# A change to a kernel

A Trainium2 kernel in Tile. Each change is traced through the code before it is run; then its result is given, and at the end why.

## The inputs

From the reference program:

~~~python
D_MODEL = 1024
BATCH = 1
SEQ = 512
DEPTH = 2
HEAD_DIM = 64
A_Q_HEADS = 8
A_KV_HEADS = 2
A_GROUP = A_Q_HEADS // A_KV_HEADS
A_WINDOW = 128
A_BLOCK = 128
B_HEADS = 8
GRID_W = 64
NA_KH = 8
NA_KW = 16
RET_HEADS = 8
RET_DK = D_MODEL // RET_HEADS
RET_DV = 2 * D_MODEL // RET_HEADS
RET_CHUNK = 128
D_FF = 4 * D_MODEL
N_EVEN = (DEPTH + 1) // 2
N_ODD = DEPTH // 2
EVEN_SPLITS = (A_Q_HEADS * HEAD_DIM, A_KV_HEADS * HEAD_DIM, A_KV_HEADS * HEAD_DIM,
               B_HEADS * HEAD_DIM, B_HEADS * HEAD_DIM, B_HEADS * HEAD_DIM)
EVEN_IN = sum(EVEN_SPLITS)
EVEN_MIX = (A_Q_HEADS + B_HEADS) * HEAD_DIM
ODD_SPLITS = (RET_HEADS * RET_DK, RET_HEADS * RET_DK, RET_HEADS * RET_DV, RET_HEADS * RET_DV)
ODD_IN = sum(ODD_SPLITS)
ODD_MIX = RET_HEADS * RET_DV
RMS_EPS = 1e-6
GN_EPS = 1e-5
kernel_name = 'hybrid_swa_natten_retention_encoder'
_drawn_inputs = setup_inputs
def setup_inputs(seed: int = 0) -> dict:
    key = jax.random.key(seed)
    ks = jax.random.split(key, 20)
    f32 = jnp.float32
    def nrm(k, shape, scale):
        return jax.random.normal(k, shape, f32) * scale
    def gain(k, shape):
        return 1.0 + 0.02 * jax.random.normal(k, shape, f32)
    hr = jnp.arange(RET_HEADS, dtype=f32)
    gamma = 1.0 - 2.0 ** (-5.0 - hr)
    base_logit = jnp.log(gamma) - jnp.log1p(-gamma)
    return {
        'x': nrm(ks[0], (BATCH, SEQ, D_MODEL), 1.0),
        'attn_norm_e': gain(ks[1], (N_EVEN, D_MODEL)),
        'w_in_e': nrm(ks[2], (N_EVEN, D_MODEL, EVEN_IN), D_MODEL ** -0.5),
        'q_norm_a': gain(ks[3], (N_EVEN, HEAD_DIM)),
        'k_norm_a': gain(ks[4], (N_EVEN, HEAD_DIM)),
        'sink_a': nrm(ks[5], (N_EVEN, A_Q_HEADS), 0.5),
        'q_norm_b': gain(ks[6], (N_EVEN, HEAD_DIM)),
        'k_norm_b': gain(ks[7], (N_EVEN, HEAD_DIM)),
        'rpb_b': nrm(ks[8], (N_EVEN, B_HEADS, 2 * NA_KH - 1, 2 * NA_KW - 1), 0.02),
        'w_out_e': nrm(ks[9], (N_EVEN, EVEN_MIX, D_MODEL), EVEN_MIX ** -0.5),
        'ret_norm_o': gain(ks[10], (N_ODD, D_MODEL)),
        'w_in_o': nrm(ks[11], (N_ODD, D_MODEL, ODD_IN), D_MODEL ** -0.5),
        'decay_fwd_o': base_logit[None] + nrm(ks[12], (N_ODD, RET_HEADS), 0.05),
        'decay_bwd_o': base_logit[None] + nrm(ks[13], (N_ODD, RET_HEADS), 0.05),
        'ret_gn_o': gain(ks[14], (N_ODD, ODD_MIX)),
        'w_out_o': nrm(ks[15], (N_ODD, ODD_MIX, D_MODEL), ODD_MIX ** -0.5),
        'mlp_norm': gain(ks[16], (DEPTH, D_MODEL)),
        'w_mlp_in': nrm(ks[17], (DEPTH, D_MODEL, D_FF), D_MODEL ** -0.5),
        'w_mlp_out': nrm(ks[18], (DEPTH, D_FF, D_MODEL), D_FF ** -0.5),
    }
def setup_inputs(seed=0):
    import zlib
    import numpy as np
    out = dict(_drawn_inputs(seed))
    spreads = {}
    factors = {'attn_norm_e': 6.672,
     'q_norm_a': 8.0,
     'k_norm_a': 8.0,
     'sink_a': 8.0,
     'q_norm_b': 8.0,
     'k_norm_b': 8.0,
     'rpb_b': 8.0,
     'ret_norm_o': 3.334,
     'ret_gn_o': 22.415,
     'mlp_norm': 7.427}
    for name, (base, spread) in spreads.items():
        noise = np.random.default_rng([zlib.crc32(name.encode()), seed]).standard_normal(out[name].shape)
        drawn = base * np.exp(spread * noise) if base else spread * noise
        out[name] = __import__('jax').numpy.asarray(drawn.astype(out[name].dtype))
    for name, factor in factors.items():
        out[name] = (out[name] * factor).astype(out[name].dtype)
    return out
~~~

## The kernel

This version passes the check below. Parts that the changes do not touch are left out, as marked.

~~~python
from contextlib import ExitStack
import numpy as np
import concourse.bass as bass
import concourse.tile as tile
from concourse import mybir
from concourse._compat import with_exitstack
F32 = mybir.dt.float32
F32R = mybir.dt.float32r
AF = mybir.ActivationFunctionType
ALU = mybir.AluOpType
PSUM = bass.MemoryType.PSUM
DRAM = bass.MemoryType.DRAM
P = 128
S = 512
D = 1024
KT = D // P
DFF = 4096
NB = S // P
HD = 64
RMS_EPS = 1e-6
GN_EPS = 1e-5
BIG = 1e30
V_ATTN, V_RET, V_MLP, V_GN, V_QA, V_KA, V_QB, V_KB = 0, 8, 16, 32, 48, 49, 50, 51
N_VEC = 52
@with_exitstack
def hybrid_encoder_kernel(
# ... lines 27 to 29 left out
    w_in_e: bass.AP,
    w_out_e: bass.AP,
    w_in_o: bass.AP,
    w_out_o: bass.AP,
    w1: bass.AP,
    w2: bass.AP,
    vecs: bass.AP,
# ... lines 37 to 43 left out
):
    nc = tc.nc
    mm = nc.tensor.matmul
    act = nc.scalar.activation
    V = nc.vector
    G = nc.gpsimd
    consts = ctx.enter_context(tc.tile_pool(name="consts", bufs=1))
    resid = ctx.enter_context(tc.tile_pool(name="resid", bufs=1))
    wpool = ctx.enter_context(tc.tile_pool(name="wpool", bufs=2))
# ... lines 53 to 59 stand in the diff
        return psum.tile([P, 512], F32, tag="aux", bufs=1, name="aux")
    def tacc():
# ... lines 62 to 75 stand in the diff
        c = h if h < 2 else h + 2
        G.memset(isl[:, c : c + 1], 2.0 ** (h + 1))
    gv = consts.tile([P, N_VEC], F32, name="gv")
    pv = aux()
    nc.tensor.transpose(pv[:, :N_VEC], vraw, ident[:N_VEC, :N_VEC])
    V.tensor_copy(gv, pv[:, :N_VEC])
    gq = consts.tile([P, 2], F32, name="gq")
    V.tensor_scalar(gq[:, 0:1], gv[:, V_QA : V_QA + 1], -0.125, None, op0=ALU.mult)
    V.tensor_scalar(gq[:, 1:2], gv[:, V_QB : V_QB + 1], -0.125, None, op0=ALU.mult)
    nsink = consts.tile([P, 8], F32, name="nsink")
    V.tensor_scalar(nsink, hb[:, 0:8], -1.0, None, op0=ALU.mult)
    def rsqrt_small(dst, v, n, pool):
        l = pool.tile([P, n], F32, tag=f"rq_l{n}", bufs=2, name="rq_l")
        act(l, v, AF.Ln)
        r0 = pool.tile([P, n], F32, tag=f"rq_r{n}", bufs=2, name="rq_r")
        act(r0, l, AF.Exp, scale=-0.5)
        t = pool.tile([P, n], F32, tag=f"rq_t{n}", bufs=2, name="rq_t")
        V.tensor_tensor(t, v, r0, op=ALU.mult)
        V.tensor_tensor(t, t, r0, op=ALU.mult)
        V.scalar_tensor_tensor(t, t, 3.0, r0, op0=ALU.subtract, op1=ALU.mult)
        V.tensor_scalar(dst, t, -0.5, None, op0=ALU.mult)
    def load_w(srcs, kc):
        raw = wpool.tile([P, 1024], F32, tag="wraw", bufs=3, name="wraw")
        cols = 1024 // kc
        rv = raw[:].rearrange("p (k c) -> p k c", k=kc)
        c = 0
        for s in srcs:
            n = s.shape[-1]
            nc.sync.dma_start(rv[:, :, c : c + n], s.rearrange("(k p) c -> p k c", p=P))
            c += n
        used = raw[:] if c == cols else rv[:, :, :c]
        hi = wpool.tile([P, 1024], F32R, tag="whi", bufs=2, name="whi")
        lo = wpool.tile([P, 1024], F32R, tag="wlo", bufs=2, name="wlo")
        hv = hi[:].rearrange("p (k c) -> p k c", k=kc)
# ... lines 110 to 137 stand in the diff
                    lh = xh[:, t * P : (t + 1) * P]
                    ll = xl[:, t * P : (t + 1) * P]
                    o = ps[t][:, :ncols]
                    mm(o, lh, hi[:, k, :ncols], start=kb + k == 0, stop=False)
                    mm(o, lh, lo[:, k, :ncols], start=False, stop=False)
                    mm(o, ll, hi[:, k, :ncols], start=False, stop=kb + k == KT - 1)
        if mid is not None:
            mid()
        for t in range(NB):
            evac(t, ps[t])
    xT = [resid.tile([P, S], F32, tag=f"xT{d}", name=f"xT{d}") for d in range(KT)]
    def new_xg():
        return [
            (
                resid.tile([P, S], F32R, tag=f"xh{d}", name=f"xh{d}"),
                resid.tile([P, S], F32R, tag=f"xl{d}", name=f"xl{d}"),
            )
            for d in range(KT)
        ]
    def split_gain(dst, src, gain):
        h, l = dst
        act(h, src, AF.Copy, scale=gain)
        V.scalar_tensor_tensor(l, src, gain, h.bitcast(F32), op0=ALU.mult, op1=ALU.subtract)
    class Norm:
        def __init__(self, vec):
            self.vec = vec
            self.xg = new_xg()
            self.sum = stat.tile([P, S], F32, tag="sqsum", name="sqsum")
            self.n = 0
        def add(self, d):
            split_gain(self.xg[d], xT[d], gv[:, self.vec + d : self.vec + d + 1])
            if self.n == 0:
                act(self.sum, xT[d], AF.Square)
            else:
                sq = stat.tile([P, S], F32, tag="sq", bufs=2, name="sq")
                act(sq, xT[d], AF.Square)
                V.tensor_tensor(self.sum, self.sum, sq, op=ALU.add)
            self.n += 1
        def rows(self):
            pb = aux()
            mm(pb, ones, self.sum, start=True, stop=True)
            v = stat.tile([P, S], F32, tag="sq", bufs=2, name="nv")
            V.tensor_scalar(v, pb, 1.0 / D, RMS_EPS, op0=ALU.mult, op1=ALU.add)
            r = stat.tile([P, S], F32, tag="rstd_b", name="rstd_b")
            t = stat.tile([P, S], F32, tag="sq", bufs=2, name="nt")
# ... lines 183 to 189 left out
        def cols(self):
            pc = aux()
            for t in range(NB):
                mm(
                    pc[:, 2 * t : 2 * t + 2],
                    self.sum[:, t * P : (t + 1) * P],
                    ones[:, 0:2],
# ... lines 197 to 200 left out
            V.tensor_scalar(v, pc[:, 0:8], 1.0 / D, RMS_EPS, op0=ALU.mult, op1=ALU.add)
# ... lines 202 to 204 left out
    def even_mixer(next_norm):
        es = ExitStack()
        pool = es.enter_context(tc.tile_pool(name="even", bufs=1))
        xg = new_xg()
        scr_v = [dram.tile([S, P], F32, name=f"scr_v{i}") for i in range(4)]
# ... lines 210 to 217 stand in the diff
            nc.sync.dma_start(
                slab, x[:, c * 256 : (c + 1) * 256].rearrange("(t p) c -> p t c", p=P)
# ... lines 220 to 236 stand in the diff
            ssq = pool.tile([P, 4, NB], F32, name="ssq")
            for c in range(4):
                for t in range(NB):
                    act(
                        mixa_f[:, t, :256],
                        slabs[c][:, t, :],
                        AF.Square,
                        accum_out=ssq[:, c, t : t + 1],
                    )
            V.tensor_tensor(ssq[:, 0:2], ssq[:, 0:2], ssq[:, 2:4], op=ALU.add)
            V.tensor_tensor(ssq[:, 0], ssq[:, 0], ssq[:, 1], op=ALU.add)
            v = pool.tile([P, NB], F32, name="ssv")
            V.tensor_scalar(v, ssq[:, 0], 1.0 / D, RMS_EPS, op0=ALU.mult, op1=ALU.add)
            rsqrt_small(rstd, v, NB, pool)
# ... lines 251 to 254 left out
        for r in range(8):
            G.dma_start(scr_b[r], rpb[:, 7 - r : 15 - r, :])
        scr_t = dram.tile([8, 16, 64, 48], F32, name="scr_t")
        for c in range(16):
            G.dma_start(
# ... lines 260 to 262 left out
        def qk_block(raw, nh, extra, parts, natural, t):
            qn = pool.tile([P, 4, 2, HD], F32, tag="qn", bufs=3, name="qn")
            r3 = raw.rearrange("p (h d) -> p h d", h=nh)
            act(qn[:, :nh, 1, :], r3, AF.Square)
            ss = pool.tile([P, 4], F32, tag="ss", bufs=3, name="ss")
            V.tensor_reduce(
                ss[:, :nh], qn[:, :nh, 1, :], axis=mybir.AxisListType.X, op=ALU.add
            )
            V.tensor_scalar(
                ss[:, :nh], ss[:, :nh], 1.0 / HD, RMS_EPS, op0=ALU.mult, op1=ALU.add
            )
            rs = pool.tile([P, 4], F32, tag="rs", bufs=3, name="rs")
            rsqrt_small(rs[:, :nh], ss[:, :nh], nh, pool)
# ... lines 276 to 283 stand in the diff
                v = dst.rearrange("p h (b s) -> p (h b) s", b=NB)
                return v[:, :, t * 32 : (t + 1) * 32]
            pt = tacc()
            for h in range(nh):
                o, idn = pt[:, h * P : (h + 1) * P], ident[:]
# ... lines 289 to 291 left out
                nc.tensor.transpose(o, qn[:, h].rearrange("p a d -> p (a d)"), idn)
            for i, (g, hi, lo) in enumerate(parts):
                p3 = pt[:, i * 256 : (i + 1) * 256].rearrange(
                    "p (a s) -> p a s", s=P if natural else 32
                )
                half = slice(HD, P) if lo is None else slice(0, P)
                act(place(hi), p3, AF.Copy, scale=g)
                V.scalar_tensor_tensor(
                    place(hi[half] if lo is None else lo),
                    p3[half],
                    g[half],
                    place(hi[half]).bitcast(F32),
                    op0=ALU.mult,
                    op1=ALU.subtract,
                )
        def raw_tile():
            return pool.tile([P, 384], F32, tag="raw", bufs=3, name="raw")
# ... lines 309 to 327 stand in the diff
            raw = raw_tile()
            act(raw, ps[:, :384], AF.Copy, scale=rstd[:, t : t + 1])
# ... lines 330 to 336 stand in the diff
                out=dst,
                in0=ps,
                in1=bias,
                op0=ALU.add,
                op1=ALU.min,
                scale=scale,
                scalar=init,
                accum_out=nm,
            )
            act(dst, dst, AF.Exp, bias=nm, scale=-1.0, accum_out=sm)
        def small(tag):
            return pool.tile([P, 4], F32, tag=tag, bufs=4, name=tag)
        def normalise(p, r, i):
            if i % 2:
                act(p, p, AF.Copy, scale=r)
            else:
                V.tensor_scalar(p, p, r, None, op0=ALU.mult)
        def p_tile():
            return pool.tile([P, 384], F32, tag="p", bufs=8, name="p")
        def pt_split(pt, n):
            h = pool.tile([P, 512], F32R, tag="pth", bufs=2, name="pth")
            l = pool.tile([P, 512], F32R, tag="ptl", bufs=2, name="ptl")
# ... lines 359 to 368 stand in the diff
            off = (k0 - n + 1) * P
            nm, sm, e = small("nm"), small("sm"), small("es")
            ptiles = []
            for g in range(4):
                h = kv * 4 + g
                ps = aux()
                q = q_a[h // 2][:, h % 2, n * P : (n + 1) * P]
                mm(ps[:, :nk], q, k_a[0][:, kv, k0 * P : k1 * P], start=True, stop=False)
                mm(ps[:, :nk], q, k_a[1][:, kv, k0 * P : k1 * P], start=False, stop=True)
                pt = p_tile()
                scores(
                    ps[:, :nk],
                    dist[:, off : off + nk],
# ... lines 382 to 384 left out
                    sm[:, g : g + 1],
                    pt[:, :nk],
                )
                ptiles.append(pt)
            V.tensor_tensor(e, nm, hb[:, kv * 4 : kv * 4 + 4], op=ALU.add)
            act(e, e, AF.Exp)
            V.tensor_tensor(sm, sm, e, op=ALU.add)
            V.reciprocal(sm, sm)
            for g in range(4):
                normalise(ptiles[g][:, :nk], sm[:, g : g + 1], g)
            o = oacc()
            for kb in range(k0, k1):
                tr = tacc()
                for g in range(4):
                    nc.tensor.transpose(
                        tr[:, g * P : (g + 1) * P],
                        ptiles[g][:, (kb - k0) * P : (kb - k0 + 1) * P],
# ... lines 402 to 421 stand in the diff
                self.q, self.k = qk_unit(), (qk_unit(), qk_unit())
                c = i * P
                def ev(t, ps):
                    raw = raw_tile()
                    act(raw, ps[:, :384], AF.Copy, scale=rstd[:, t : t + 1])
                    nc.sync.dma_start(scr_v[i][t * P : (t + 1) * P, :], raw[:, 256:384])
# ... lines 428 to 441 stand in the diff
                    scr_t[:, :, i * 16 : (i + 1) * 16, :].rearrange("r c q m -> (r c) (q m)"),
                )
            def attend(self):
                self.mixf = pool.tile([P, S], F32, tag="mixf", bufs=2, name="mixf")
                for hl in range(2):
                    self.head(hl)
            def head(self, hl):
                rv = self.rpb[:, hl].rearrange("p k (j c) -> p j k c", j=3)
                def bias(a, nj, j0):
                    nb = pool.tile([P, 384], F32, tag="nb", bufs=2, name="nb")
                    for j in range(nj):
                        sl = slice(a + j * P, a + (j + 1) * P)
                        G.tensor_tensor(
                            nb[:, j * P : (j + 1) * P].rearrange("p (k c) -> p k c", k=8),
                            mask[:, sl].rearrange("p (k c) -> p k c", k=8),
                            rv[:, j0 + j],
                            op=ALU.subtract,
                        )
                    return nb
                nm, sm = small("nm"), small("sm")
                ptiles = []
                for n in range(NB):
                    k0, k1 = max(n - 1, 0), min(n + 2, NB)
                    nk = (k1 - k0) * P
                    if n != 2:
                        nb = bias(*((0, 2, 1), (256, 3, 0), None, (640, 2, 0))[n])
                    ps = aux()
                    q = self.q[:, hl, n * P : (n + 1) * P]
                    ks = slice(k0 * P, k1 * P)
                    mm(ps[:, :nk], q, self.k[0][:, hl, ks], start=True, stop=False)
                    mm(ps[:, :nk], q, self.k[1][:, hl, ks], start=False, stop=True)
                    pt = p_tile()
                    scores(
                        ps[:, :nk],
                        nb[:, :nk],
# ... lines 477 to 479 left out
                        sm[:, n : n + 1],
                        pt[:, :nk],
                    )
                    ptiles.append((pt, k0, nk))
                V.reciprocal(sm, sm)
                for n in range(NB):
# ... lines 486 to 492 stand in the diff
                    for n in range(n0, n1):
                        pt, k0, _ = ptiles[n]
                        nc.tensor.transpose(
                            tr[:, (n - n0) * P : (n - n0 + 1) * P],
                            pt[:, (kb - k0) * P : (kb - k0 + 1) * P],
                            ident,
                        )
# ... lines 500 to 508 stand in the diff
                        kb == NB - 1,
# ... lines 510 to 520 stand in the diff
        pairs = [Pair(0), Pair(1)]
        pairs[0].attend()
        pairs.append(Pair(2))
        pairs[1].attend()
        pairs.append(Pair(3))
        mix = new_xg()
        for k in range(4):
            v_split(mix[k][0], mix[k][1], mixa_f[:, k, :])
        for i in range(4):
            if i > 1:
                pairs[i].attend()
            v_split(mix[4 + i][0], mix[4 + i][1], pairs[i].mixf)
        def ev_add(d0, final):
            def ev(m, ps):
                d = d0 + m
                V.tensor_tensor(xT[d], xT[d], ps, op=ALU.add)
                if final:
                    next_norm().add(d)
            return ev
        for d in range(0, KT, 2):
            proj_a(w_out_e, 0, 4, d * P, mix[:4], ev_add(d, False))
# ... lines 542 to 548 stand in the diff
                hid = [
                    (
                        pool.tile([P, S], F32R, tag=f"hh{k}", name="hh"),
                        pool.tile([P, S], F32R, tag=f"hl{k}", name="hl"),
                    )
                    for k in range(8)
                ]
                for c in range(4):
                    def ev(m, ps):
                        hh, hl = hid[2 * c + m]
                        t = pool.tile([P, S], F32, tag="t", bufs=2, name="t")
                        V.scalar_tensor_tensor(t, ps, 0.0, rb, op0=ALU.max, op1=ALU.mult)
                        h = pool.tile([P, S], F32, tag="h", bufs=2, name="h")
                        act(h, t, AF.Square)
                        nc.scalar.copy(hh, h)
                        V.tensor_tensor(hl, h, hh.bitcast(F32), op=ALU.subtract)
                    if rb is None:
                        rb = norm.rows()
                    proj_a(w1[layer], 0, 8, q * 1024 + c * 256, norm.xg, ev)
                for d0 in range(0, KT, 2):
                    def ev2(m, ps):
                        d = d0 + m
# ... lines 571 to 577 stand in the diff
        dx = hb[:, 8:24]
        n = 16
        lg = pool.tile([P, n], F32, name="lg")
        u = pool.tile([P, n], F32, name="ls_u")
        s2 = pool.tile([P, n], F32, name="ls_s2")
        pl = pool.tile([P, n], F32, name="ls_p")
        V.tensor_scalar(u, dx, -1.0, None, op0=ALU.mult)
        V.tensor_tensor(u, u, dx, op=ALU.min)
        act(u, u, AF.Exp)
        V.tensor_scalar(s2, u, 2.0, None, op0=ALU.add)
        V.reciprocal(s2, s2)
        V.tensor_tensor(u, u, s2, op=ALU.mult)
        V.tensor_tensor(s2, u, u, op=ALU.mult)
        V.tensor_scalar(pl, s2, 1.0 / 17, 1.0 / 15, op0=ALU.mult, op1=ALU.add)
        for c in (13, 11, 9, 7, 5, 3, 1):
            V.tensor_tensor(pl, pl, s2, op=ALU.mult)
            V.tensor_scalar(pl, pl, 1.0 / c, None, op0=ALU.add)
        V.tensor_tensor(pl, pl, u, op=ALU.mult)
        V.tensor_scalar(u, dx, 0.0, None, op0=ALU.min)
# ... lines 597 to 602 stand in the diff
        rc = norm.cols()
        xg = norm.xg
        def half(tag, bufs):
            return pool.tile([P, S], F32R, tag=tag, bufs=bufs, name=tag)
        def split(src, tag, bufs):
            h = half(tag + "h", bufs)
            l = half(tag + "l", bufs)
            nc.scalar.copy(h, src)
            V.tensor_tensor(l, src, h.bitcast(F32), op=ALU.subtract)
# ... lines 612 to 668 stand in the diff
                    t = tmp()
                    o0 = 384 - jb * P
                    V.tensor_tensor(t, ps, strip[:, o0 : o0 + S], op=ALU.mult)
                    at.append(split(t, "at", 5))
# ... lines 673 to 727 stand in the diff
        def get():
            if name not in norms:
                norms[name] = Norm(vec)
            return norms[name]
        return get
    n_mlp0, n_odd, n_mlp1 = lazy("m0", V_MLP), lazy("odd", V_RET), lazy("m1", V_MLP + 8)
    even_mixer(n_mlp0)
# ... lines 735 to 754 stand in the diff
    rel = np.arange(3 * P)[None, :] - P - q[:, None]
    dist = np.where(np.abs(rel) <= P, np.abs(rel), BIG).astype(np.float32)
    parts = []
    for cb, js in ((0, (0, 1)), (1, (-1, 0, 1)), (3, (-1, 0))):
        qc = cb * 16 + q % 16
        start = np.clip(qc - 8, 0, 48)
        for j in js:
            kc = (cb + j) * 16 + q % 16
            ok = (kc[None, :] >= start[:, None]) & (kc[None, :] < start[:, None] + 16)
            parts.append(np.where(ok, 0.0, BIG).astype(np.float32))
    mask = np.concatenate(parts, axis=1)
    delta = (np.arange(896)[None, :] - 384 - q[:, None]).astype(np.float32)
    return ident, dist, mask, delta
def kernel(**inputs):
    import concourse.bacc as bacc
    from concourse.bass_utils import run_bass_kernel_spmd
    a = {k: np.asarray(v) for k, v in inputs.items()}
    assert all(v.dtype == np.float32 for v in a.values())
    ident, dist, mask, delta = _constants()
    two = lambda v: np.concatenate([v.reshape(1, HD)] * 2, axis=1)
    vecs = np.concatenate(
# ... lines 776 to 822 left out
~~~

## The check

Each version is built for the chip and then run in the instruction-level simulator with its race detector on. The run must end, and the outputs must be finite and agree with the reference within bounds. A version can fail by a data race, a semaphore race, a deadlock, NaN or inf, wrong values, a read of memory that it has not written, or a refusal by the build. The simulator fills memory that was never written with NaN and refuses most reads of bytes that still belong to an earlier tile. Tile gives a tile its slot at its first write; tiles of one tag take their slots in the order in which the code first writes them, while other ready work may be reordered; a deadlock over slots is found when the kernel is built.

## Change 1, to the kernel above

~~~diff
--- before.py
+++ after.py
@@ -53,7 +53,6 @@
     stat = ctx.enter_context(tc.tile_pool(name="stat", bufs=1))
     psum = ctx.enter_context(tc.tile_pool(name="psum", bufs=1, space=PSUM))
     dram = ctx.enter_context(tc.tile_pool(name="dram", bufs=1, space=DRAM))
-    nc.scalar.preload_act_table_set("natural_log_exp_and_others")
     def acc():
         return psum.tile([P, 512], F32, tag="acc", bufs=4, name="acc")
     def aux():
@@ -62,14 +61,17 @@
         return psum.tile([P, 512], F32, tag="tacc", bufs=2, name="tacc")
     def oacc():
         return psum.tile([P, 512], F32, tag="oacc", bufs=1, name="oacc")
+    vraw = consts.tile([N_VEC, P], F32, name="vraw")
+    nc.scalar.dma_start(vraw, vecs)
     ident = consts.tile([P, P], F32, name="ident")
     nc.scalar.dma_start(ident, ident_d)
-    vraw = consts.tile([N_VEC, P], F32, name="vraw")
-    nc.scalar.dma_start(vraw, vecs)
+    nc.scalar.preload_act_table_set("natural_log_exp_and_others")
     hb = consts.tile([P, 24], F32, name="hb")
     nc.scalar.dma_start(hb, heads.partition_broadcast(P))
     ones = consts.tile([P, P], F32, name="ones")
     G.memset(ones, 1.0)
+    ones_r = consts.tile([P, P], F32R, name="ones_r")
+    V.tensor_copy(ones_r, ones)
     isl = consts.tile([P, 10], F32, name="isl")
     G.memset(isl[:, 2:4], 1.0)
     for h in range(8):
@@ -110,28 +112,44 @@
         lv = lo[:].rearrange("p (k c) -> p k c", k=kc)
         hu = hi[:] if c == cols else hv[:, :, :c]
         lu = lo[:] if c == cols else lv[:, :, :c]
-        nc.scalar.copy(hu, used)
-        V.tensor_tensor(lu, used, hu.bitcast(F32), op=ALU.subtract)
+        with tc.high_priority(60):
+            nc.scalar.copy(hu, used)
+            V.tensor_tensor(lu, used, hu.bitcast(F32), op=ALU.subtract)
         return hv, lv
-    def proj_a(w, r0, nk, c0, xs, evac):
+    def proj_a(w, r0, nk, c0, xs, evac, serial=False):
         ps = [acc(), acc()]
-        for kb in range(0, nk, 4):
-            hi, lo = load_w([w[r0 + kb * P : r0 + (kb + 4) * P, c0 : c0 + 256]], 4)
-            for k in range(4):
-                xh, xl = xs[kb + k]
-                for m in range(2):
-                    cs = slice(m * P, (m + 1) * P)
-                    st = kb + k == 0
-                    mm(ps[m], hi[:, k, cs], xh, start=st, stop=False)
-                    mm(ps[m], hi[:, k, cs], xl, start=False, stop=False)
-                    mm(ps[m], lo[:, k, cs], xh, start=False, stop=kb + k == nk - 1)
-        for m in range(2):
-            evac(m, ps[m])
-    def proj_b(srcs, ncols, xs, evac, mid=None):
+        chunks = {}
+        def weights(kb):
+            if kb not in chunks:
+                rows = slice(r0 + kb * P, r0 + (kb + 4) * P)
+                chunks[kb] = load_w([w[rows, c0 : c0 + 256]], 4)
+            return chunks[kb]
+        ks = range(nk)
+        if serial:
+            order = [(k, m) for m in range(2) for k in ks]
+        else:
+            order = [(k, m) for k in ks for m in range(2)]
+        for k, m in order:
+            hi, lo = weights(k - k % 4)
+            xh, xl = xs[k]
+            cs = slice(m * P, (m + 1) * P)
+            mm(ps[m], hi[:, k % 4, cs], xh, start=k == 0, stop=False)
+            mm(ps[m], hi[:, k % 4, cs], xl, start=False, stop=False)
+            mm(ps[m], lo[:, k % 4, cs], xh, start=False, stop=k == nk - 1)
+            if k == nk - 1 and serial:
+                evac(m, ps[m])
+        if not serial:
+            for m in range(2):
+                evac(m, ps[m])
+    def proj_b(srcs, ncols, xs, evac, pre=None, post=None, mid=None):
         ps = [acc() for _ in range(NB)]
         kc = 1024 // 512
         for kb in range(0, KT, kc):
+            if pre is not None:
+                pre(kb)
             hi, lo = load_w([s[kb * P : (kb + kc) * P, :] for s in srcs], kc)
+            if post is not None:
+                post(kb)
             for t in range(NB):
                 for k in range(kc):
                     xh, xl = xs[kb + k]
@@ -210,8 +228,10 @@
         scr_b = dram.tile([8, 8, 8, 64], F32, name="scr_b")
         def qk_unit(dtype=F32R):
             return pool.tile([P, 2, S], dtype, tag="qk", bufs=12, name="qk")
-        slabs = []
-        for c in range(4):
+        slabs, held = [], {}
+        banks = [tacc, tacc, aux, oacc]
+        def load_x(d0):
+            c = d0 // 2
             slab = qk_unit(F32)[:].rearrange("p a b -> p (a b)").rearrange(
                 "p (t c) -> p t c", t=NB
             )
@@ -220,17 +240,17 @@
             )
             slabs.append(slab)
             for m in range(2):
-                d = 2 * c + m
-                pt = tacc() if d % 2 else acc()
+                d = d0 + m
+                pt = banks[d % 4]()
                 for t in range(NB):
                     nc.tensor.transpose(
                         pt[:, t * P : (t + 1) * P], slab[:, t, m * P : (m + 1) * P], ident
                     )
                 split_gain(xg[d], pt, gv[:, V_ATTN + d : V_ATTN + d + 1])
-                if d % 2:
-                    nc.scalar.copy(xT[d], pt)
-                else:
-                    V.tensor_copy(xT[d], pt)
+                held[d] = pt
+        def keep_x(d0):
+            nc.scalar.copy(xT[d0], held[d0])
+            V.tensor_copy(xT[d0 + 1], held[d0 + 1])
         mixa_f = pool.tile([P, 4, S], F32, name="mixa_f")
         rstd = pool.tile([P, NB], F32, name="rstd")
         def token_norms():
@@ -276,8 +296,8 @@
             if extra is not None:
                 V.tensor_tensor(rs[:, :nh], rs[:, :nh], extra, op=ALU.mult)
             rb3 = rs[:, :nh].unsqueeze(2).to_broadcast([P, nh, HD])
-            V.tensor_tensor(qn[:, :nh, 0, :], r3, rb3, op=ALU.mult)
-            G.tensor_tensor(qn[:, :nh, 1, :], r3, rb3, op=ALU.mult)
+            for a in range(2):
+                G.tensor_tensor(qn[:, :nh, a, :], r3, rb3, op=ALU.mult)
             def place(dst):
                 if natural:
                     return dst[:, :, t * P : (t + 1) * P]
@@ -309,19 +329,21 @@
         def v_split(h, l, raw):
             nc.scalar.copy(h, raw)
             V.tensor_tensor(l, raw, h.bitcast(F32), op=ALU.subtract)
-        def v_tiles():
-            return [
-                pool.tile([P, NB, P], F32R, tag=tag, bufs=4, name=tag) for tag in ("vh", "vl")
-            ]
+        def v_tile():
+            return pool.tile([P, NB, 2, 2, HD], F32R, tag="v", bufs=4, name="v")
         k_a = (qk_unit(), qk_unit())
         q_a = [qk_unit() for _ in range(4)]
-        va_h, va_l = v_tiles()
+        va = v_tile()
         gqa, gka = gq[:, 0:1], gv[:, V_KA : V_KA + 1]
         gqb, gkb = gq[:, 1:2], gv[:, V_KB : V_KB + 1]
         def ev_a0(t, ps):
             raw = raw_tile()
             act(raw, ps[:, :384], AF.Copy, scale=rstd[:, t : t + 1])
-            v_split(va_h[:, t, :], va_l[:, t, :], raw[:, 256:384])
+            v_split(
+                va[:, t, :, 0, :],
+                va[:, t, :, 1, :],
+                raw[:, 256:384].rearrange("p (h d) -> p h d", h=2),
+            )
             parts = [(gqa, q_a[0], None), (gka, *k_a)]
             qk_block(raw[:, :256], 4, isl[:, 0:4], parts, True, t)
         def ev_a1(t, ps):
@@ -330,7 +352,7 @@
             parts = [(gqa, q_a[1], None), (gqa, q_a[2], None)]
             qk_block(raw[:, :256], 4, isl[:, 4:8], parts, True, t)
             qk_block(raw[:, 256:], 2, isl[:, 8:10], [(gqa, q_a[3], None)], True, t)
-        proj_b([w_in_e[:, 0:128], w_in_e[:, 512:768]], 384, xg, ev_a0, token_norms)
+        proj_b([w_in_e[:, 0:128], w_in_e[:, 512:768]], 384, xg, ev_a0, load_x, keep_x, token_norms)
         proj_b([w_in_e[:, 128:512]], 384, xg, ev_a1)
         def scores(ps, bias, scale, init, nm, sm, dst):
             V.tensor_tensor_reduce(
@@ -359,10 +381,13 @@
             nc.scalar.copy(h[:, :n], pt[:, :n])
             V.tensor_tensor(l[:, :n], pt[:, :n], h[:, :n].bitcast(F32), op=ALU.subtract)
             return h, l
-        def pv_mm(o, vh, vl, ph, pl, start, stop):
-            mm(o, vh, ph, start=start, stop=False, skip_group_check=True)
-            mm(o, vh, pl, start=False, stop=False, skip_group_check=True)
-            mm(o, vl, ph, start=False, stop=stop, skip_group_check=True)
+        def pv_mm(o, v, ph, pl, start, stop):
+            v = v.rearrange("p a d -> p (a d)")
+            mm(o, v, ph, start=start, stop=False, skip_group_check=True)
+            mm(o, v, pl, start=False, stop=stop, skip_group_check=True)
+        def o_sum(dst, e, lo, hi):
+            nc.scalar.copy(dst, lo if e == 0 else hi)
+            V.tensor_tensor(dst, hi if e == 0 else lo, dst, op=ALU.add)
         def window_group(kv, n):
             k0, k1 = max(n - 1, 0), min(n + 2, NB)
             nk = (k1 - k0) * P
@@ -402,20 +427,16 @@
                         ident,
                     )
                 ph, pl = pt_split(tr, 512)
-                vs = slice(kv * HD, (kv + 1) * HD)
-                pv_mm(
-                    o[:HD, :],
-                    va_h[:, kb, vs],
-                    va_l[:, kb, vs],
-                    ph,
-                    pl,
-                    kb == k0,
-                    kb == k1 - 1,
+                pv_mm(o, va[:, kb, kv], ph, pl, kb == k0, kb == k1 - 1)
+            o4 = o[:].rearrange("p (k e q) -> p k e q", k=2, e=2)
+            ts = slice(n * P, (n + 1) * P)
+            for e in range(2):
+                o_sum(
+                    mixa_f[e * HD : (e + 1) * HD, 2 * kv : 2 * kv + 2, ts],
+                    e,
+                    o4[HD:P, :, e, :],
+                    o4[:HD, :, e, :],
                 )
-            o4 = o[:HD, :].rearrange("p (k e q) -> p k e q", k=2, e=2)
-            ts = slice(n * P, (n + 1) * P)
-            nc.scalar.copy(mixa_f[:HD, 2 * kv : 2 * kv + 2, ts], o4[:, :, 0, :])
-            V.tensor_copy(mixa_f[HD:P, 2 * kv : 2 * kv + 2, ts], o4[:, :, 1, :])
         class Pair:
             def __init__(self, i):
                 self.i = i
@@ -428,14 +449,15 @@
                     parts = [(gqb, self.q, None), (gkb, *self.k)]
                     qk_block(raw[:, :256], 4, None, parts, False, t)
                 proj_b([w_in_e[:, b + c : b + c + P] for b in (768, 1280, 1792)], 384, xg, ev)
-                self.vh, self.vl = v_tiles()
+                self.v = v_tile()
                 vp = pool.tile([P, NB, P], F32, tag="vp", bufs=1, name="vp")
                 for r in range(8):
                     nc.sync.dma_start(
                         vp[r * 16 : (r + 1) * 16],
                         scr_v[i][r * 64 : (r + 1) * 64, :].rearrange("(b c) f -> c b f", c=16),
                     )
-                v_split(self.vh, self.vl, vp)
+                vv = self.v[:].rearrange("p b h a d -> p (b h) a d")
+                v_split(vv[:, :, 0], vv[:, :, 1], vp[:].rearrange("p b (h d) -> p (b h) d", h=2))
                 self.rpb = pool.tile([P, 2, 8, 48], F32, tag="rpbt", bufs=1, name="rpbt")
                 nc.sync.dma_start(
                     self.rpb[:].rearrange("p h k m -> p (h k m)"),
@@ -486,7 +508,6 @@
                     pt, _, nk = ptiles[n]
                     normalise(pt[:, :nk], sm[:, n : n + 1], n)
                 o = oacc()
-                vs = slice(hl * HD, (hl + 1) * HD)
                 for kb in range(NB):
                     n0, n1 = max(kb - 1, 0), min(kb + 2, NB)
                     tr = tacc()
@@ -500,9 +521,8 @@
                     w = (n1 - n0) * P
                     ph, pl = pt_split(tr, w)
                     pv_mm(
-                        o[:HD, n0 * P : n1 * P],
-                        self.vh[:, kb, vs],
-                        self.vl[:, kb, vs],
+                        o[:, n0 * P : n1 * P],
+                        self.v[:, kb, hl],
                         ph[:, :w],
                         pl[:, :w],
                         kb == 0,
@@ -510,11 +530,8 @@
                     )
                 e = hl * HD
                 dst = self.mixf[e : e + HD, :].rearrange("p (r b c) -> p b r c", r=8, b=4)
-                src = o[:HD, :].rearrange("p (b r c) -> p b r c", r=8, b=4)
-                if hl:
-                    V.tensor_copy(dst, src)
-                else:
-                    nc.scalar.copy(dst, src)
+                src = o[:].rearrange("p (b r c) -> p b r c", r=8, b=4)
+                o_sum(dst, hl, src[HD:P], src[:HD])
         for kv in range(2):
             for n in range(NB):
                 window_group(kv, n)
@@ -542,7 +559,7 @@
         for d in range(0, KT, 2):
             proj_a(w_out_e, 512, 4, d * P, mix[4:], ev_add(d, True))
         es.close()
-    def mlp(layer, norm, on_final):
+    def mlp(layer, norm, on_final, last=False):
         with tc.tile_pool(name=f"mlp{layer}", bufs=1) as pool:
             rb = None
             for q in range(4):
@@ -571,7 +588,7 @@
                         V.tensor_tensor(xT[d], xT[d], ps, op=ALU.add)
                         if q == 3:
                             on_final(d, pool)
-                    proj_a(w2[layer], q * 1024, 8, d0 * P, hid, ev2)
+                    proj_a(w2[layer], q * 1024, 8, d0 * P, hid, ev2, last and q == 3 and d0 == KT - 2)
     def odd_mixer(norm, next_norm):
         es = ExitStack()
         pool = es.enter_context(tc.tile_pool(name="odd", bufs=1))
@@ -597,6 +614,10 @@
         V.scalar_tensor_tensor(lg, pl, -2.0, u, op0=ALU.mult, op1=ALU.add)
         nlb = pool.tile([P, 8], F32, name="nlb")
         V.tensor_scalar(nlb, lg[:, 8:16], -1.0, None, op0=ALU.mult)
+        gn = pool.tile([P, 16], F32, name="gn")
+        V.tensor_scalar(gn, gv[:, V_GN : V_GN + 16], -1.0 / 512, None, op0=ALU.mult)
+        gn_eps = pool.tile([P, 1], F32, name="gn_eps")
+        G.memset(gn_eps, GN_EPS)
         delta = pool.tile([P, 896], F32, name="delta")
         nc.scalar.dma_start(delta, delta_d)
         rb = norm.rows()
@@ -612,57 +633,59 @@
             return h, l
         def tmp(bufs=3):
             return pool.tile([P, S], F32, tag="tmp", bufs=bufs, name="tmp")
-        for qt in range(4):
-            heads_q = (2 * qt, 2 * qt + 1)
-            qs, ks = [None, None], [None, None]
-            def ev_q(m, ps):
-                t = tmp()
-                V.tensor_tensor(t, ps, rb, op=ALU.mult)
-                qs[m] = split(t, "q", 3)
-            def ev_k(m, ps):
-                t = tmp()
-                V.scalar_tensor_tensor(
-                    t, ps, float(np.float32(P**-0.5)), rb, op0=ALU.mult, op1=ALU.mult
-                )
-                ks[m] = split(t, "k", 3)
-            vs = [None] * NB
-            def ev_v(t, ps):
-                r = pool.tile([P, S], F32, tag="vr", bufs=2, name="vr")
-                sm = pool.tile([P, 2], F32, tag="vsum", bufs=2, name="vsum")
-                for h in range(2):
-                    act(
-                        r[:, h * 256 : (h + 1) * 256],
-                        ps[:, h * 256 : (h + 1) * 256],
-                        AF.Copy,
-                        scale=rc[:, 2 * t : 2 * t + 1],
-                        accum_out=sm[:, h : h + 1],
+        class Quarter:
+            def __init__(self, qt):
+                self.qt = qt
+            def project(self):
+                qt = self.qt
+                self.q, self.k, self.v = [None] * 2, [None] * 2, [None] * NB
+                def ev_q(m, ps):
+                    t = tmp()
+                    V.tensor_tensor(t, ps, rb, op=ALU.mult)
+                    self.q[m] = split(t, "q", 3)
+                def ev_k(m, ps):
+                    t = tmp()
+                    V.scalar_tensor_tensor(
+                        t, ps, float(np.float32(P**-0.5)), rb, op0=ALU.mult, op1=ALU.mult
                     )
-                V.tensor_scalar(sm, sm, 1.0 / 256, None, op0=ALU.mult)
-                vh, vl = half("vh", 5), half("vl", 5)
-                for h in range(2):
-                    c = slice(h * 256, (h + 1) * 256)
-                    m = sm[:, h : h + 1]
-                    V.tensor_scalar(r[:, c], r[:, c], m, None, op0=ALU.subtract)
-                nc.scalar.copy(vh, r)
-                V.tensor_tensor(vl, r, vh.bitcast(F32), op=ALU.subtract)
-                vs[t] = (vh, vl)
-            proj_a(w_in_o, 0, 8, qt * 256, xg, ev_q)
-            proj_a(w_in_o, 0, 8, 1024 + qt * 256, xg, ev_k)
-            proj_b([w_in_o[:, 2048 + qt * 512 : 2560 + qt * 512]], 512, xg, ev_v)
-            os_, rs = {}, {}
-            for hl in range(2):
-                h = heads_q[hl]
+                    self.k[m] = split(t, "k", 3)
+                def ev_v(t, ps):
+                    r = pool.tile([P, S], F32, tag="vr", bufs=2, name="vr")
+                    sm = pool.tile([P, 2], F32, tag="vsum", bufs=2, name="vsum")
+                    for h in range(2):
+                        c = slice(h * 256, (h + 1) * 256)
+                        act(
+                            r[:, c],
+                            ps[:, c],
+                            AF.Copy,
+                            scale=rc[:, 2 * t : 2 * t + 1],
+                            accum_out=sm[:, h : h + 1],
+                        )
+                    V.tensor_scalar(sm, sm, 1.0 / 256, None, op0=ALU.mult)
+                    for h in range(2):
+                        c = slice(h * 256, (h + 1) * 256)
+                        V.tensor_scalar(r[:, c], r[:, c], sm[:, h : h + 1], None, op0=ALU.subtract)
+                    self.v[t] = split(r, "v", 5)
+                proj_a(w_in_o, 0, 8, qt * 256, xg, ev_q)
+                proj_a(w_in_o, 0, 8, 1024 + qt * 256, xg, ev_k)
+                proj_b([w_in_o[:, 2048 + qt * 512 : 2560 + qt * 512]], 512, xg, ev_v)
+            def retain(self):
+                self.o, self.r = {}, {}
+                for hl in range(2):
+                    self.head(hl)
+            def head(self, hl):
+                h = 2 * self.qt + hl
                 strip = pool.tile([P, 896], F32, tag="strip", bufs=2, name="strip")
                 V.tensor_scalar(strip, delta, nlb[:, h : h + 1], None, op0=ALU.mult)
                 V.scalar_tensor_tensor(
                     strip, delta, lg[:, h : h + 1], strip, op0=ALU.mult, op1=ALU.min
                 )
                 act(strip, strip, AF.Exp)
+                (qh, ql), (kh, kl) = self.q[hl], self.k[hl]
                 at = []
                 for jb in range(NB):
                     ps = aux()
                     js = slice(jb * P, (jb + 1) * P)
-                    (qh, ql), (kh, kl) = qs[hl], ks[hl]
                     mm(ps, kh[:, js], qh, start=True, stop=False)
                     mm(ps, kh[:, js], ql, start=False, stop=False)
                     mm(ps, kl[:, js], qh, start=False, stop=True)
@@ -673,55 +696,69 @@
                 sq = None
                 for dv in range(2):
                     o = oacc()
+                    c = slice(hl * 256 + dv * P, hl * 256 + (dv + 1) * P)
                     for jb in range(NB):
-                        c = slice(hl * 256 + dv * P, hl * 256 + (dv + 1) * P)
-                        (vh, vl), (ah, al) = vs[jb], at[jb]
+                        (vh, vl), (ah, al) = self.v[jb], at[jb]
                         mm(o, vh[:, c], ah, start=jb == 0, stop=False)
                         mm(o, vh[:, c], al, start=False, stop=False)
                         mm(o, vl[:, c], ah, start=False, stop=jb == NB - 1)
                     of = pool.tile([P, S], F32, tag="of", bufs=4, name="of")
                     nc.scalar.copy(of, o)
-                    os_[hl, dv] = of
+                    self.o[hl, dv] = of
                     s = pool.tile([P, S], F32, tag="gsq", bufs=2, name="gsq")
                     act(s, of, AF.Square)
                     if dv:
                         V.tensor_tensor(s, s, sq, op=ALU.add)
                     sq = s
-                pb = aux()
-                mm(pb, ones, sq, start=True, stop=True)
-                v = pool.tile([P, S], F32, tag="gsq", bufs=2, name="gv")
-                V.tensor_scalar(v, pb, 1.0 / 256, GN_EPS, op0=ALU.mult, op1=ALU.add)
+                pb = tacc()
+                sh = pool.tile([P, S], F32R, tag="gsh", bufs=1, name="gsh")
+                sl = pool.tile([P, S], F32R, tag="gsl", bufs=1, name="gsl")
+                nc.scalar.copy(sh, sq)
+                G.tensor_tensor(sl, sq, sh[:].bitcast(F32), op=ALU.subtract)
+                mm(pb, ones_r, sh, start=True, stop=False)
+                mm(pb, ones_r, sl, start=False, stop=True)
                 r = pool.tile([P, S], F32, tag="gr", bufs=2, name="gr")
                 t = tmp()
-                act(t, v, AF.Ln)
+                act(t, pb, AF.Ln, scale=1.0 / 256, bias=gn_eps)
                 act(r, t, AF.Exp, scale=-0.5)
-                V.tensor_tensor(t, v, r, op=ALU.mult)
-                V.tensor_tensor(t, t, r, op=ALU.mult)
-                V.scalar_tensor_tensor(t, t, 3.0, r, op0=ALU.subtract, op1=ALU.mult)
-                V.tensor_scalar(r, t, -0.5, None, op0=ALU.mult)
-                rs[hl] = r
-            zs = [None] * 4
-            for c in range(2):
-                def ev_g(m, ps):
-                    i = 2 * c + m
-                    gt = pool.tile([P, S], F32, tag="gt", bufs=2, name="gt")
-                    V.tensor_tensor(gt, ps, rb, op=ALU.mult)
-                    act(gt, gt, AF.Silu)
-                    of = os_[c, m]
-                    gi = V_GN + 4 * qt + i
-                    V.scalar_tensor_tensor(
-                        of, of, gv[:, gi : gi + 1], rs[c], op0=ALU.mult, op1=ALU.mult
-                    )
-                    V.tensor_tensor(of, of, gt, op=ALU.mult)
-                    zs[i] = split(of, "z", 4)
-                proj_a(w_in_o, 0, 8, 4096 + qt * 512 + c * 256, xg, ev_g)
-            for d0 in range(0, KT, 2):
-                def ev_o(m, ps):
-                    d = d0 + m
-                    V.tensor_tensor(xT[d], xT[d], ps, op=ALU.add)
-                    if qt == 3:
-                        next_norm().add(d)
-                proj_a(w_out_o, qt * 512, 4, d0 * P, zs, ev_o)
+                act(t, r, AF.Square)
+                V.scalar_tensor_tensor(t, pb, 256 * GN_EPS, t, op0=ALU.add, op1=ALU.mult)
+                V.scalar_tensor_tensor(r, t, 768.0, r, op0=ALU.subtract, op1=ALU.mult)
+                self.r[hl] = r
+            def gate(self):
+                self.z = [None] * 4
+                for c in range(2):
+                    def ev_g(m, ps):
+                        i = 2 * c + m
+                        gt = pool.tile([P, S], F32, tag="gt", bufs=2, name="gt")
+                        V.tensor_tensor(gt, ps, rb, op=ALU.mult)
+                        act(gt, gt, AF.Silu)
+                        of = self.o[c, m]
+                        gi = 4 * self.qt + i
+                        V.scalar_tensor_tensor(
+                            of, of, gn[:, gi : gi + 1], self.r[c], op0=ALU.mult, op1=ALU.mult
+                        )
+                        V.tensor_tensor(of, of, gt, op=ALU.mult)
+                        self.z[i] = split(of, "z", 4)
+                    proj_a(w_in_o, 0, 8, 4096 + self.qt * 512 + c * 256, xg, ev_g)
+            def output(self):
+                for d0 in range(0, KT, 2):
+                    def ev_o(m, ps):
+                        d = d0 + m
+                        V.tensor_tensor(xT[d], xT[d], ps, op=ALU.add)
+                        if self.qt == 3:
+                            next_norm().add(d)
+                    proj_a(w_out_o, self.qt * 512, 4, d0 * P, self.z, ev_o)
+        quarters = [Quarter(i) for i in range(4)]
+        quarters[0].project()
+        for i in range(4):
+            quarters[i].retain()
+            if i:
+                quarters[i - 1].output()
+            quarters[i].gate()
+            if i < 3:
+                quarters[i + 1].project()
+        quarters[3].output()
         es.close()
     norms = {}
     def lazy(name, vec):
@@ -735,20 +772,18 @@
     mlp(0, n_mlp0(), lambda d, pool: n_odd().add(d))
     odd_mixer(n_odd(), n_mlp1)
     def store(d, pool):
-        if d % 2 == 0:
-            return
+        po = (tacc, aux, oacc)[d % 3]()
         for t in range(NB):
-            po = aux()
-            for m in range(2):
-                nc.tensor.transpose(
-                    po[:, m * P : (m + 1) * P],
-                    xT[d - 1 + m][:, t * P : (t + 1) * P],
-                    ident,
-                )
-            o = pool.tile([P, 256], F32, tag="o", bufs=4, name="o")
-            nc.scalar.copy(o, po[:, :256])
-            nc.sync.dma_start(out[t * P : (t + 1) * P, (d - 1) * P : (d + 1) * P], o)
-    mlp(1, n_mlp1(), store)
+            nc.tensor.transpose(
+                po[:, t * P : (t + 1) * P], xT[d][:, t * P : (t + 1) * P], ident
+            )
+        o = pool.tile([P, S], F32, tag="o", bufs=3, name="o")
+        nc.scalar.copy(o, po)
+        nc.sync.dma_start(
+            out[:, d * P : (d + 1) * P].rearrange("(t p) c -> p t c", p=P),
+            o[:].rearrange("p (t c) -> p t c", t=NB),
+        )
+    mlp(1, n_mlp1(), store, last=True)
 def _constants():
     ident = np.eye(P, dtype=np.float32)
     q = np.arange(P)
~~~

### Trace

1. Hunks in order:
   - Head: `vraw` loads before `ident`, the table preload moves down, and `ones_r` (F32R, [128,128]) is new.
   - `load_w`: the split runs under `tc.high_priority(60)`.
   - `proj_a`: chunk cache `chunks` and a `serial` order. `proj_b`: hooks `pre`/`post`.
   - `load_x`/`keep_x`: transposes go into `tacc, tacc, aux, oacc` in place of `acc`, with `held`.
   - `qk_block`: both products on GpSimd.
   - V: one tile `v` [128,4,2,2,64], hi and lo side by side. `pv_mm` issues two matmuls with M=128, and `o_sum` folds the halves.
   - `mlp`: `last`.
   - Odd mixer: `gn`, `gn_eps`, class `Quarter`, tags `gsh`/`gsl`, norm sum in `tacc`, Newton step rescaled.
   - `store`: one bank per `d`, tag `o` [128,512] with 3 buffers.

2. Head. `ones_r` is written by `V.tensor_copy(ones_r, ones)` after `G.memset(ones, 1.0)`, and Tile orders that RAW. It is read only in the odd mixer. The move of the preload touches no memory.

3. `proj_a` order. For nk=8 and not serial: k=0 m=0, k=0 m=1, …, k=4 loads the second chunk. This is the old sequence. Serial: m=0 runs k=0..7 and loads chunks 0 and 4. Then m=1 returns to chunk 0. Does chunk 0 still hold its slot? `whi` and `wlo` have 2 buffers and just two chunks live, so it does. The start flag is `k == 0` per bank, so each of the two accumulators opens once.

4. First projection. kb=0: `load_x(0)` takes both `tacc` banks, `keep_x(0)` reads them. kb=2: `aux` and `oacc`. kb=4: `tacc` again, after `keep_x(0)` in code order. kb=6: `aux`, `oacc` after `keep_x(2)`. The four `acc` banks belong to `ps`; 4+1+2+1 = 8 banks. Slabs take 4 of the 12 `qk` slots, plus 6 for `k_a`/`q_a` at their first writes. `token_norms` arrives as `mid`, the seventh argument, and by then four slabs are listed. No cycle of slots shows.

5. `qk_block`. Does the GpSimd write of `qn[..., 1, :]` destroy the squares? The reduce reads them before `ss`, hence before `rs`, which the product reads. Operands are all SBUF, so the no-PSUM rule for GpSimd is kept.

6. V layout. `va[:, kb, kv]` is [128,2,64], merged to 128 contiguous columns: 0..63 hi, 64..127 lo. Rows 0..63 collect vh·(ph+pl), rows 64..127 vl·(ph+pl). In `head`, kb=0 opens columns 0..255 with start; kb=1 writes 0..383, where 256..383 have clear bits and are overwritten first, then accumulated. kb=3 writes 256..511. The Trainium skill's PSUM page states that the first flag clears the whole bank over the written quadrants, which now are all four, and no other group shares the bank.

7. `o_sum`. e=0: ScalarE copies rows 64..127 to partitions 0..63, then VectorE adds PSUM rows 0..63 to `dst`. e=1: rows 0..63 go to 64..127, then rows 64..127 are added. One PSUM input each, input partitions match. In `head` the output has three free dims (4,8,16), within three step/count pairs. Values are complete.

8. Norm arithmetic. With S=`pb`, v=S/256+eps. Ln takes scale 1/256 and bias `gn_eps`; r≈v^-0.5. t=(S+256eps)·r²=256·v·r². r becomes 256(v·r²−3)r. Times gain·(−1/512) it is gain·0.5(3−v·r²)r. This matches the old step.

9. `Quarter` order for i=1: `retain(1)` needs four `of` slots; `gate(0)` has turned the old ones into `z`. `output(0)` reads `z` before `gate(1)` rewrites it. `project(2)` follows `retain(1)`, so `q`, `k`, `v` are free. The order is sound.

10. Does the odd pool fit? `gsh` and `gsl` are new 2048-byte tags, and nothing is dropped: `gsq` keeps 2 buffers. The printed odd pool is complete. Bytes per partition:
   - `lg`, `ls_u`, `ls_s2`, `ls_p` 256; `nlb` 32; `gn` 64; `gn_eps` 32; `delta` 3584; `vsum` 64: 4032.
   - `qh`/`ql` 3 each 12288; `kh`/`kl` 12288; `ath`/`atl` 5 each 20480; `vh`/`vl` 20480; `zh`/`zl` 4 each 16384: 81920.
   - `tmp` 6144; `vr` 4096; `strip` 7168; `of` 8192; `gsq` 4096; `gr` 4096; `gt` 4096: 37888.
   - `gsh`+`gsl`: 4096.
   Sum: 127936.

11. Pools open beside it:
   - `consts`: `ident`, `vraw`, `ones`, `ones_r` 512 each, `gv` 224, `hb` 96, `isl` 64, `gq` and `nsink` 32 each: 2496 at 32-byte padding.
   - `resid`: `xT` 16384, `xh`/`xl` 32768: 49152.
   - `wpool`: `wraw` 3×4096, `whi` and `wlo` 2×4096 each: 28672.
   - `stat`: `sqsum` 2048, `sq` 4096, `rstd_b` 2048: 8192, plus a few small tiles for `cols`, in lines left out.
   Sum: 88512. Total: 127936 + 88512 = 216448 bytes, a lower bound as far as the printed tiles go.

12. The limit. The Trainium skill's SBUF page gives 224 KiB active less 16 KiB of descriptor scratch, about 208 KiB or 212992 bytes. 216448 exceeds that by 3456. The old version, without `gsh`, `gsl`, `gn`, `gn_eps` and `ones_r`, is 4096+96+512 = 4704 lower: 211744, which fits with 1248 to spare. The count thus agrees with the passing version. Does anything free room while `odd` is open? `even` is closed by `es.close()`, the MLP pool by its `with`; `consts`, `resid`, `wpool` and `stat` last for the whole kernel. Nothing does.

13. Remaining places. `sl` is written by GpSimd from SBUF operands as F32R, so it is rounded at its producer. `pb` as `tacc` has two banks and no other user in the odd mixer. `store`: d=0..7 uses `tacc, aux, oacc` in turn, each [128,512] bank is filled by four transposes and copied before the DMA; `o` reaches 6144 bytes in a small pool. The serial evac of d=6 runs before m=1, with xT[6] final.

14. Weighing. Arithmetic, order and banks hold where printed. The one fault found is certain on every schedule if usable space is the stated 208 KiB: the odd mixer needs about 211.4 KiB. It is met at build, before any run. The doubt is the exact usable figure, given as approximate. The forecast is a refusal for lack of SBUF space.

Verdict before the run: the build refuses it (chance of passing: 23 in 100).

### Result

The version was refused by the build.

~~~text
ValueError: Not enough space for pool "odd" with 124.9375 kb per partition, max_allocated=0 in MemoryType.SB. There was 121.15625 kb per partition left
  Pool allocated at kernel.py:594
  line 855, in kernel: hybrid_encoder_kernel(tc, *args)
~~~

## Trying a fix

Steps 10 to 12 found this. Step 10's 127936 bytes are exactly the message's 124.9375 kb for pool "odd"; 121.15625 kb are left, so 3872 bytes must go. Tags `gsh` and `gsl` set it off; `ath`/`atl` have five slots, four filled per head.

~~~diff
--- before.py
+++ after.py
@@ -712,6 +712,5 @@
                     sq = s
                 pb = tacc()
-                sh = pool.tile([P, S], F32R, tag="gsh", bufs=1, name="gsh")
-                sl = pool.tile([P, S], F32R, tag="gsl", bufs=1, name="gsl")
+                sh, sl = half("ath", 5), half("atl", 5)
                 nc.scalar.copy(sh, sq)
                 G.tensor_tensor(sl, sq, sh[:].bitcast(F32), op=ALU.subtract)
~~~

The two dropped tags give back 4096 bytes: the odd pool falls to 120.9375 kb, 224 bytes below what is left. Each head now fills four slots of `ath` and `atl` plus a fifth for the sums, and the next head's first write waits for the sums' first write and for matmuls already issued, all earlier in the code, so no cycle of slots arises. The remaining doubt is a fault hidden behind the refusal, such as the three free dims in `o_sum` or the bank order in `load_x`. Chance of passing: 82 in 100.

The patched version passed the check.

The run confirms that the odd pool now fits and that no fault behind the refusal shows in the simulator; the patched version was not run on a chip. The patch cures the fault. It keeps the hi/lo norm sum on `ones_r` and gives up the spare fifth slot of `ath` and `atl`, into which the next head's first split could go before the current head's `at` tiles were released.

## Why change 1 failed

The deciding rule is the build's: a pool must fit, at its full size, in what the pools open beside it leave per partition. A tag costs its largest tile times its buffers, however briefly a tile is used. Before the change the odd pool took 127936 − 4192 = 123744 bytes, and the norm sum used the buffers of `gsq` without a tag of its own. That, with no `ones_r` in `consts`, left 832 bytes.

On a chip. The build refuses this version, so no program exists and nothing reaches a chip.

The trace in hindsight. The forecast was right. Steps 10 to 12 decided it.

Step 12 has false figures, "exceeds that by 3456" and "fits with 1248 to spare": the true values are 3872 and 832. Both miss by 416 bytes: step 11 summed the other pools at 88512, a lower bound, and 212992 is only about the usable space. Step 11 had named small `cols` tiles in lines left out as missing from its sum, and called the sum a lower bound; whether they make up all of the 416 bytes cannot be seen from the printed lines. Step 14's "about 211.4 KiB" rests on the same sum, a lower bound.

The message does not print the usable total, but about 208 KiB agrees with its figures. The trace named no second fault, and the run of the patched version showed none. Its steps on order, banks and arithmetic could not be tested by the refused version; the patched version, which keeps those lines apart from the two tags, passed with them.

To carry over. When a change adds tiles or buffers to any pool, add up every tag's largest tile times its buffers in bytes, with padding, over all pools open at the same moment. Check also whether an existing tag with slots large enough has one free at that point.
